# A change to a kernel

A Trainium2 kernel in Tile. Each change is traced through the code before it is run; then its result is given, and at the end why.

## The reference

~~~python
import numpy as np
def setup_inputs():
    batch, seq, dim = 32, 256, 1024
    return {
        "x": np.random.randn(batch, seq, dim).astype(np.float32),
        "y": np.random.randn(batch, seq, dim).astype(np.float32),
    }
def reference(x: np.ndarray, y: np.ndarray) -> np.ndarray:
    batch, seq, dim = x.shape
    result = np.zeros((batch, seq, dim * 2), dtype=np.float32)
    result[..., 0::2] = x
    result[..., 1::2] = y
    return result.astype(np.float32)
import numpy as _np_drawn
_drawn = setup_inputs
def setup_inputs():
    _np_drawn.random.seed(255864058)
    return _drawn()
~~~

## The kernel

This version passes the check below.

~~~python
import concourse.bass as bass
import concourse.tile as tile
from concourse import mybir
def _interleave(nc, x, y, out):
    P = 128
    W = 8192
    H = W // 2
    total = 1
    for s in x.shape:
        total *= s
    n = total // (P * W)
    assert n * P * W == total
    def rows(ap, names, k):
        flat = ap.rearrange("b s d -> (b s d)")
        return flat[k * names : (k + 1) * names].rearrange("(p w) -> p w", p=P)
    fp32 = mybir.dt.float32
    xt = [nc.alloc_sbuf_tensor(f"xt{b}", [P, W], fp32).ap() for b in (0, 1)]
    yt = [nc.alloc_sbuf_tensor(f"yt{b}", [P, W], fp32).ap() for b in (0, 1)]
    ot = [nc.alloc_sbuf_tensor(f"ot{b}", [P, W], fp32).ap() for b in (0, 1)]
    xsem = [nc.alloc_semaphore(f"xsem{b}") for b in (0, 1)]
    hsem = nc.alloc_semaphore("hsem")
    ysem = [nc.alloc_semaphore(f"ysem{b}") for b in (0, 1)]
    woven = nc.alloc_semaphore("woven")
    osem = [nc.alloc_semaphore(f"osem{b}") for b in (0, 1)]
    xs = [rows(x, P * W, k) for k in range(n)]
    ys = [rows(y, P * W, k) for k in range(n)]
    os_ = [rows(out, 2 * P * W, k) for k in range(n)]
    Q = W // 4
    def parts(k, h):
        return [slice(0, W)] if k or h else [slice(0, Q), slice(Q, W)]
    def stored(k, h):
        return 16 * sum(len(parts(j, h)) for j in range(k))
    nc.sync.dma_start(out=xt[0][:, :H], in_=xs[0][:, :H]).then_inc(xsem[0], 16)
    nc.scalar.dma_start(out=xt[0][:, H:], in_=xs[0][:, H:]).then_inc(hsem, 16)
    for k in range(n):
        b = k % 2
        if k >= 2:
            nc.sync.wait_ge(woven, 4 * (k - 2) + 3)
        if k:
            nc.sync.dma_start(out=xt[b], in_=xs[k]).then_inc(xsem[b], 16)
        if k >= 2:
            nc.sync.wait_ge(woven, 4 * (k - 2) + 4)
        nc.sync.dma_start(out=yt[b], in_=ys[k]).then_inc(ysem[b], 16)
    for k in range(n):
        b = k % 2
        for h in (0, 1):
            c = slice(h * H, (h + 1) * H)
            if h == 0:
                nc.vector.wait_ge(xsem[b], 16 * (k // 2 + 1))
            elif k == 0:
                nc.vector.wait_ge(hsem, 16)
            if k:
                nc.vector.wait_ge(osem[h], stored(k, h))
            nc.vector.tensor_copy(out=ot[h][:, 0::2], in_=xt[b][:, c]).then_inc(woven, 1)
            if h == 0:
                nc.vector.wait_ge(ysem[b], 16 * (k // 2 + 1))
            nc.vector.tensor_copy(out=ot[h][:, 1::2], in_=yt[b][:, c]).then_inc(woven, 1)
    for k in range(n):
        for h in (0, 1):
            nc.scalar.wait_ge(woven, 4 * k + 2 * h + 2)
            for c in parts(k, h):
                nc.scalar.dma_start(
                    out=os_[k][:, h * W : (h + 1) * W][:, c], in_=ot[h][:, c]
                ).then_inc(osem[h], 16)
    nc.scalar.wait_ge(osem[0], stored(n, 0))
    used = sorted(s.num for s in [*xsem, hsem, *ysem, woven, osem[0]])
    assert used == list(range(used[0], used[-1] + 1)), used
    nc.scalar.sem_clear(range(used[0], used[-1] + 1))
    nc.sync.nop(nofuse=True).wait_op(osem[1], stored(n, 1), "sem-ge").then_inc(
        osem[1], -stored(n, 1)
    )
def kernel_body(tc, x, y, out):
    nc = tc.nc
    tc.close()
    tc.compile()
    _interleave(nc, x, y, out)
    blocks = nc.main_func.blocks
    for engine in (mybir.EngineType.SP, mybir.EngineType.Activation):
        opening = blocks[0].instructions
        at, moved = next(
            (b, i)
            for b in blocks[1:]
            for i in b.instructions
            if i.engine == engine and i.opcode == "DMACopy"
        )
        assert not (moved.sync_info and moved.sync_info.on_wait)
        body = at.instructions
        body.remove(moved)
        gate = next(
            n
            for n, i in enumerate(opening)
            if i.engine == engine and i.opcode == "Drain"
        )
        opening.insert(gate, moved)
        at.instructions = body
        blocks[0].instructions = opening
_INS = ['x', 'y']
_OUTS = [((32, 256, 2048), 'float32')]
def kernel(**inputs):
    import numpy as _np
    import concourse.bacc as _bacc
    import concourse.tile as _tile
    from concourse import mybir as _mybir
    from concourse.bass_utils import run_bass_kernel_spmd as _run
    nc = _bacc.Bacc("TRN2", target_bir_lowering=False, num_devices=1)
    arrays, args = {}, []
    for name in _INS:
        a = _np.ascontiguousarray(inputs[name])
        if a.dtype.kind in "iu":
            a = a.astype(_np.int64)
        arrays[f"in_{name}_dram"] = a
        args.append(nc.dram_tensor(f"in_{name}_dram", a.shape, _mybir.dt.from_np(a.dtype), kind="ExternalInput").ap())
    for i, (shape, dtype) in enumerate(_OUTS):
        dt = _mybir.dt.from_np(_np.dtype(dtype))
        args.append(nc.dram_tensor(f"out_{i}_dram", shape, dt, kind="ExternalOutput").ap())
    with _tile.TileContext(nc) as tc:
        kernel_body(tc, *args)
    r = _run(nc, [arrays], core_ids=[0])
    got = tuple(r.results[0][f"out_{i}_dram"] for i in range(len(_OUTS)))
    return got[0]
~~~

## The check

Each version is built for the chip and then run in the instruction-level simulator with its race detector on. The run must end, and the outputs must be finite and agree with the reference within bounds. A version can fail by a data race, a semaphore race, a deadlock, NaN or inf, wrong values, a read of memory that it has not written, or a refusal by the build. The simulator fills memory that was never written with NaN and refuses most reads of bytes that still belong to an earlier tile. Tile gives a tile its slot at its first write; tiles of one tag take their slots in the order in which the code first writes them, while other ready work may be reordered; a deadlock over slots is found when the kernel is built.

## Change 1, to the kernel above

~~~diff
--- before.py
+++ after.py
@@ -17,8 +17,10 @@
     xt = [nc.alloc_sbuf_tensor(f"xt{b}", [P, W], fp32).ap() for b in (0, 1)]
     yt = [nc.alloc_sbuf_tensor(f"yt{b}", [P, W], fp32).ap() for b in (0, 1)]
     ot = [nc.alloc_sbuf_tensor(f"ot{b}", [P, W], fp32).ap() for b in (0, 1)]
+    spare = nc.alloc_sbuf_tensor("spare", [8, 16], fp32).ap()
     xsem = [nc.alloc_semaphore(f"xsem{b}") for b in (0, 1)]
     hsem = nc.alloc_semaphore("hsem")
+    tsem = nc.alloc_semaphore("tsem")
     ysem = [nc.alloc_semaphore(f"ysem{b}") for b in (0, 1)]
     woven = nc.alloc_semaphore("woven")
     osem = [nc.alloc_semaphore(f"osem{b}") for b in (0, 1)]
@@ -58,12 +60,15 @@
     for k in range(n):
         for h in (0, 1):
             nc.scalar.wait_ge(woven, 4 * k + 2 * h + 2)
+            if k == h == 0:
+                nc.scalar.dma_start(out=spare, in_=xs[0][:8, :16]).then_inc(tsem, 16)
             for c in parts(k, h):
                 nc.scalar.dma_start(
                     out=os_[k][:, h * W : (h + 1) * W][:, c], in_=ot[h][:, c]
                 ).then_inc(osem[h], 16)
+    nc.scalar.wait_ge(tsem, 16)
     nc.scalar.wait_ge(osem[0], stored(n, 0))
-    used = sorted(s.num for s in [*xsem, hsem, *ysem, woven, osem[0]])
+    used = sorted(s.num for s in [*xsem, hsem, tsem, *ysem, woven, osem[0]])
     assert used == list(range(used[0], used[-1] + 1)), used
     nc.scalar.sem_clear(range(used[0], used[-1] + 1))
     nc.sync.nop(nofuse=True).wait_op(osem[1], stored(n, 1), "sem-ge").then_inc(
~~~

### Trace

1. Hunk 1 adds `spare`, an SBUF tensor [8, 16] fp32, and semaphore `tsem`, allocated between `hsem` and `ysem`. Hunk 2 adds one load on the scalar queue from `xs[0][:8, :16]` into `spare`, incrementing `tsem` by 16, issued only when k = h = 0. It also adds `wait_ge(tsem, 16)` before the final `osem[0]` wait and puts `tsem` in `used`. No PSUM or pool tags are touched.

2. Space. Two each of `xt`, `yt`, `ot`, all [128, 8192] fp32, take 6 × 32768 = 196608 bytes per partition. `spare` adds 16 × 4 = 64, giving 196672. The Trainium skill's SBUF page gives about 208 KiB usable, 212992 bytes, so about 16 KiB remain.

3. Legality of the new load. The total is 32·256·1024 = 2^23 elements, so n = 8. `xs[0]` is [128, 8192], and `[:8, :16]` is [8, 16], the shape of `spare`, in the same dtype. It is a plain DRAM-to-SBUF copy on the scalar queue with no cast, in 64-byte rows. Indices are in bounds, and small runs cost only speed.

4. Memory ordering. Who else touches `spare`? No line reads it and only this load writes it. It has its own allocation, so it shares no bytes with `xt`, `yt` or `ot`. Its source is input `x`, which the kernel only reads; the `xt[0]` loads of the same bytes are reads too.

5. Does the new load disturb the gate of the first store? The scalar order is: `hsem` load, `wait_ge(woven, 2)`, spare load, store of `ot[0]` columns 0:2048, store of columns 2048:8192. If the wait is attached to the next instruction, it lands on the spare load. Semaphore waits are done by the issuing sequencer before dispatch, per the Trainium skill's DMA page, so the stores behind it are still issued after woven ≥ 2. Both `ot[0]` copies have completed by then. The second store never had a wait of its own. Closed by queue issue order, with no claim about completion order.

6. Count of `tsem`. The condition `k == h == 0` holds in one of the 16 (k, h) trips. A middle trip such as k = 4, h = 1 waits woven ≥ 20 and adds nothing; the last, k = 7, h = 1, waits woven ≥ 32. So `tsem` reaches 16 exactly once. The load has 8 partitions, so probably 8 engines, and the remaining increments come early; but the wait asks for the full 16, which means all data landed. No second DMA increments `tsem`, so nothing can fill the count early.

7. Clearing. Could `sem_clear` meet a late increment of `tsem`? The scalar engine waits `tsem` ≥ 16, then `osem[0]` ≥ `stored(8, 0)` = 16·(2 + 7) = 144, then clears. Increment, wait and clear are in order. The other cleared semaphores keep their ordering: the last h = 0 store follows woven ≥ 30, and the h = 1 store wait on woven ≥ 32 precedes the clear on the same queue. Vector's waits on `xsem`, `hsem` and `ysem` all precede its final increments; sync's waits precede loads whose data those copies need. `osem[1]` is handled by sync as before, at 16·8 = 128.

8. Contiguity of `used`. Allocation order is xsem0, xsem1, hsem, tsem, ysem0, ysem1, woven, osem0, osem1. With `tsem` listed, the first eight must be consecutive. Omitting `tsem` would have left a gap; it is in the list. The number formerly given to `osem[1]` now goes to `osem[0]`; successive allocation leaves no gap.

9. Hoisting in `kernel_body`. It takes the first DMACopy of each engine in `blocks[1:]`. For Activation that is still the `hsem` load of `xt[0][:, H:]`, issued before every loop and without a wait. The spare load comes later, so the `on_wait` assert is not met by it.

10. Progress. Does the new wait block anything? It comes after all the stores are issued, and the load it waits for depends only on woven ≥ 2. That needs vector's first two copies, which wait on the first x and y loads and on no store. `osem` increments are unchanged: k = 1, h = 0 still waits 32, supplied by the two k = 0 stores. No cycle arises.

11. Weighing: outputs come from unchanged copies and stores, and `spare` feeds nothing. The riskiest additions are the spare load between the woven wait and the first store, closed by issue order, and the clear of `tsem`, closed by `wait_ge(tsem, 16)`. A pass is forecast; the small remaining doubt is semaphore numbering.

Verdict before the run: it passes the check (chance of passing: 94 in 100).

### Result

The version passed the check. It also gave the right result on a Trainium2 chip.

## Why change 1 passed

A near version failed with a semaphore race:

~~~text
SemaphoreRace: Activation (I-176) increments semaphore 102:hsem from 16 to 32 and is not ordered after DVE (I-117)'s wait for it >= 16, which can be met by Activation (I-84) (incremented it to 16) and also by this update: on hardware the wait may pass after either.
~~~

From that version to this one:

~~~diff
--- before.py
+++ after.py
@@ -21,4 +21,5 @@
     xsem = [nc.alloc_semaphore(f"xsem{b}") for b in (0, 1)]
     hsem = nc.alloc_semaphore("hsem")
+    tsem = nc.alloc_semaphore("tsem")
     ysem = [nc.alloc_semaphore(f"ysem{b}") for b in (0, 1)]
     woven = nc.alloc_semaphore("woven")
@@ -61,12 +62,12 @@
             nc.scalar.wait_ge(woven, 4 * k + 2 * h + 2)
             if k == h == 0:
-                nc.scalar.dma_start(out=spare, in_=xs[0][:8, :16]).then_inc(hsem, 16)
+                nc.scalar.dma_start(out=spare, in_=xs[0][:8, :16]).then_inc(tsem, 16)
             for c in parts(k, h):
                 nc.scalar.dma_start(
                     out=os_[k][:, h * W : (h + 1) * W][:, c], in_=ot[h][:, c]
                 ).then_inc(osem[h], 16)
-    nc.scalar.wait_ge(hsem, 32)
+    nc.scalar.wait_ge(tsem, 16)
     nc.scalar.wait_ge(osem[0], stored(n, 0))
-    used = sorted(s.num for s in [*xsem, hsem, *ysem, woven, osem[0]])
+    used = sorted(s.num for s in [*xsem, hsem, tsem, *ysem, woven, osem[0]])
     assert used == list(range(used[0], used[-1] + 1)), used
     nc.scalar.sem_clear(range(used[0], used[-1] + 1))
~~~

The place that could most easily break is the wait that guards `xt[0][:, H:]`: at k = 0, h = 1 the vector engine does `nc.vector.wait_ge(hsem, 16)`. The spare load is issued on the scalar queue after `wait_ge(woven, 2)`. That value follows the two h = 0 copies and says nothing about vector having passed its `hsem` wait or about the `hsem` load having landed, so the spare load can run beside that wait and the load of `xt[0][:, H:]`.

The line that keeps this right is `.then_inc(tsem, 16)`. `hsem` keeps a single increment and `tsem` has one DMA, one wait for the full 16, then the clear.

In the near version the same load increments `hsem`. The message says that Activation I-176 takes `hsem` from 16 to 32 unordered with DVE I-117's wait for 16, which I-84 can also meet. I-84 is likely the moved `hsem` load and I-176 the spare load. The rule that decides it is the message's. The Trainium skill's DMA page gives the hardware reason: two DMAs in flight on one semaphore can fill a count before the first has landed. Its rule for the engine count gives the [8, 16] load 8 engines, so 8 of its 16 increments come at once. The near version on a chip: not run.

`tsem` sits beside `hsem` and in `used`, so the contiguity assert holds.

The trace in hindsight. The forecast was right. Step 6 decided it: `tsem` receives one DMA's 16 and is waited for in full, so "nothing can fill the count early". That is exactly the property the near version lacks on `hsem`, though no step asked whether vector's `hsem` wait could overlap the spare load. Recounted: `stored(8, 0)` is 144, `stored(8, 1)` is 128, and `used` holds eight semaphores. The result settles the doubt in step 11 about semaphore numbering, since the assert on `used` did not fire, and the space of step 2, 196672 bytes.

To carry over. When a DMA is added to a queue, check whether the semaphore it increments has a wait elsewhere that may still be pending when the DMA is issued, while the increments which that wait counts may not have arrived either; here the `woven` gate covered neither vector's `hsem` wait nor the increment it counts, and a separate semaphore avoids the race.
